# A change to a kernel

A Trainium2 kernel in raw Bass. Each change is traced through the code before it is run; then its result is given, and at the end why.

## The inputs

From the reference program:

~~~python
D_MODEL = 1024
BATCH = 1
SEQ = 256
DEPTH = 2
MIX_WIDTH = D_MODEL
SSD_HEADS = 8
SSD_HEAD_DIM = 64
SSD_INNER = SSD_HEADS * SSD_HEAD_DIM
SSD_GROUPS = 2
SSD_STATE = 128
SSD_CONV = 4
SSD_CHUNK = 256
SSD_XBC = SSD_INNER + 2 * SSD_GROUPS * SSD_STATE
SC_HEADS = 4
SC_HEAD_DIM = 64
SC_WIDTH = SC_HEADS * SC_HEAD_DIM
SC_CONV = 3
NSA_HEADS = 4
NSA_HEAD_DIM = 64
NSA_WIDTH = NSA_HEADS * NSA_HEAD_DIM
NSA_KV = NSA_HEAD_DIM
CMP_BLOCK = 32
CMP_STRIDE = 16
CMP_HIDDEN = 128
SEL_BLOCK = 64
SEL_TOPK = 16
SEL_LOCAL = 2
WINDOW = 512
Q_BLOCK = 128
ROPE_THETA = 10000.0
D_FF = 2752
FFN_CONV = 3
EPS = 1e-6
NEG = -1e30
FORCE = 1e9
IN_SIZES = (SSD_INNER, SSD_XBC, SSD_HEADS, SC_WIDTH, SC_WIDTH, SC_WIDTH, NSA_WIDTH,
            NSA_KV, NSA_KV, NSA_KV, NSA_KV, NSA_KV, NSA_KV, 3 * NSA_HEADS)
N_IN = sum(IN_SIZES)
GRID_W = 64
CTX_LEN = 256
N_MIXERS = 4
N_MOD = 9
D_FF_2 = 2816
ROPE_BASE = 10000.0
ROPE_DIM = 64
NEG_INF = -1e30
MLA_HEADS = 8
MLA_Q_RANK = 512
MLA_NOPE = 128
def setup_inputs(seed=0):
    out = dict(first_inputs(seed))
    for name, value in second_inputs(seed + 1).items():
        if name != "x":
            out[name + "_2"] = value
    return out
def setup_inputs(seed=0):
    import zlib
    import numpy as np
    out = dict(_drawn_inputs(seed))
    spreads = {}
    factors = {'ssd_d': 5.875,
     'ssd_norm_w': 3.509,
     'cmp_k_pos': 8.0,
     'cmp_v_pos': 8.0,
     'ffn_norm_w': 3.17,
     'ffn_conv_b': 3.16,
     'final_norm_w': 2.776,
     'mod_b_2': 2.872,
     'norm_g_2': 8.0,
     'final_norm_g_2': 2.802,
     'mla_q_norm_2': 8.0,
     'mla_kv_norm_2': 8.0,
     'swa_sink_2': 8.0}
    for name, (base, spread) in spreads.items():
        noise = np.random.default_rng([zlib.crc32(name.encode()), seed]).standard_normal(out[name].shape)
        drawn = base * np.exp(spread * noise) if base else spread * noise
        out[name] = jnp.asarray(drawn.astype(out[name].dtype))
    for name, factor in factors.items():
        out[name] = (out[name] * factor).astype(out[name].dtype)
    return out
~~~

## The kernel

This version passes the check below. Parts that the changes do not touch are left out, as marked.

~~~python
from contextlib import ExitStack
import concourse.bass as bass
import numpy as np
from concourse import mybir
F32 = mybir.dt.float32
F32R = mybir.dt.float32r
ALU = mybir.AluOpType
ACT = mybir.ActivationFunctionType
AXX = mybir.AxisListType.X
P = 128
DM = 1024
KD = DM // P
T = 256
EPS = 1e-6
NEG = -1e30
LAYERS = 2
HEADS, HDIM, GROUPS, STATE = 8, 64, 2, 128
# ... lines 18 to 23 left out
TM = HEADS + 64 + 64 + 12
U_KCVC, U_VCKC, U_KS, U_KW, U_Q, U_SCB, U_SCC, U_SCH, U_XBC, U_Z, U_TILES = 0, 1, 2, 3, 4, 6, 8, 10, 12, 20, 24
PAD = 3
UW = PAD + T
# ... lines 28 to 30 left out
RAW = 4
HALVES = 2
PANEL = 2048
# ... lines 34 to 50 left out
IN_ORDER = (0, 1, 3, 7, 8, 9, 10, 11, 12, 5, 6, 4)
IN_PANELS = len(IN_ORDER)
# ... lines 53 to 58 left out
SPLIT_AT = {}
# ... lines 60 to 65 left out
        SPLIT_AT[_at] = len(SPLIT_AT)
# ... lines 67 to 86 left out
FRONT = tuple(k * TM + T - TM for k in range(2, KD + 1, 2))
FRONT = tuple(zip((0,) + FRONT[:-1], FRONT))
FRONT_HALVES = ((0, FRONT[1][1]), (FRONT[1][1], FRONT[3][1]))
# ... lines 90 to 101 left out
def whole_norm(tiles, a=0, b=T):
# ... lines 103 to 107 left out
    out, at = {}, 0
# ... lines 109 to 112 left out
PARAMS, PARAM_W = table(
# ... lines 114 to 124 left out
        self.at = {}
    def take(self, name, n):
        base = self.at.get(name, 0)
        self.at[name] = base + n
        return base
# ... lines 130 to 152 left out
    at = KD * P if (name, n) == raws_of(name, 1)[-1] and name.endswith("_in") else 0
# ... lines 154 to 163 left out
def half_slot(name, n):
    return SPLIT_AT[name, n] % HALVES
def two_blocks(nc, xT, ctxT, params_d, consts_d, weights, out_d):
    ctx = ExitStack()
    with ctx:
        bytes_at = [nc.sbuf_base + 31 & ~31]
        def sb(name, shape, dt=F32, at=None):
            off = bytes_at[0] if at is None else at
            size = 4 * int(np.prod(shape[1:])) + 31 & ~31
            if at is None:
                bytes_at[0] += size
            assert off + size <= nc.sbuf_usable_end, name
            return nc.alloc_sbuf_tensor_at("sb_" + name, shape, dt, offset=off)
        sems = {}
        def S(name):
            if name not in sems:
                sems[name] = ctx.enter_context(nc.semaphore(name))
            return sems[name]
        raw = [sb(f"raw{s}", [P, PANEL]) for s in range(RAW)]
        w_hi = [sb(f"w_hi{s}", [P, PANEL], F32R) for s in range(HALVES)]
        w_lo = [sb(f"w_lo{s}", [P, PANEL], F32R) for s in range(HALVES)]
        res = sb("res", [P, KD, 2 * T])
        H = bytes_at[0]
        bytes_at[0] += 32768
        h_wide = [sb(f"h_{n}", [P, KD, 2 * T], F32R, at=H + 16384 * i) for i, n in enumerate(("hi", "lo"))]
        h_thin = [sb(f"hx_{n}", [P, KD, T], F32R, at=H + 8192 * i) for i, n in enumerate(("hi", "lo"))]
# ... lines 190 to 195 stand in the diff
        kvv = sb("kvv", [P, T], at=H + 28672)
        sct = sb("sct", [P, 2, T], at=H + 26624)
        M = bytes_at[0]
# ... lines 199 to 202 left out
        normed_f = sb("normed", [P, KD, 2 * T], at=M)
        first_squares = sb("first_squares", [P, KD, T], at=M + 16384)
        params = sb("params", [P, PARAM_W])
# ... lines 206 to 208 left out
        sq = sb("sq", [P, 2, 2 * T])
        sq_sum = sb("sq_sum", [P, 2 * T])
        eps = sb("eps", [P, 1])
        eps_squared = sb("eps_squared", [P, 1])
        first_gain = sb("first_gain", [P, KD])
# ... lines 214 to 219 stand in the diff
        sbS = sb("sbS", [P, 2, 512], at=A)
# ... lines 221 to 231 left out
        products = sb("products", [P, DM], at=A + 6144)
# ... lines 233 to 249 left out
        bank = [ctx.enter_context(nc.psum_tensor(f"bank{b}", [P, 512], F32)) for b in range(8)]
        def par(name, a=0, b=None):
            at, w = PARAMS[name]
            return params[:, at + a:at + (w if b is None else b)]
        def con(name, a=0, b=None):
            at, w = CONSTS[name]
            return consts[:, at + a:at + (w if b is None else b)]
# ... lines 257 to 261 left out
        U, at = region(0, U_TILES, UW)
        xc, at = region(at, 8, T)
        xdt, at = region(at, 2, INNER)
        yss = U[:, 0:4, PAD:UW]
        nsa_y = U[:, 4:6, PAD:UW]
        krq, at = region(at, 4, T)
        tm, at = region(at, 2, TM)
        acsT, at = region(at, T)
        nPCT, at = region(at, 2, P)
        lat_hi = sb("lat_hi", [P, 6, 512], F32R, at=M)
        lat_lo = [sb(f"lat_lo{i}", [P, 3, 512], F32R, at=H + 16384 * i + 10240) for i in range(2)]
        key_rope, at = region(6 * 512, 512)
# ... lines 274 to 284 left out
        sq_q, at = region(KD * 2 * T, 8, T)
        sq_qrot, at = region(at, 8, T)
        sq_k, at = region(at, SWA_KV, 512)
        sq_v, at = region(at, 4, T)
# ... lines 289 to 297 left out
        def h_of(N):
            return h_wide if N > T else h_thin
# ... lines 300 to 305 left out
        def mod(l, c, k, s):
            q = (l * N_MOD + c) * KD + k
            return modT[:, q, s:s + 1]
# ... lines 309 to 318 left out
        rstd_spread = bank[7][:, T:2 * T]
# ... lines 320 to 322 left out
        def in_bank(j):
            return bank[(j + 1) % 2 if j < 9 else 0]
# ... lines 325 to 332 left out
        def streams(n):
            return [(s, s * T) for s in range(n // T)]
        block = ctx.enter_context(nc.Block())
        @block.sync
        def _(sp):
            for q in (0, 2):
# ... lines 339 to 347 stand in the diff
                sp.wait_ge(S("raw_free"), k + 1)
                slot = raw_slot(name, n)
# ... lines 350 to 356 stand in the diff
            sp.wait_ge(S("stored"), 16 * (KD // 2))
# ... lines 358 to 374 left out
        def _(pe):
            tally = Tally()
            take = tally.take
            def mm(out, lhsT, rhs, start, stop):
                return nc.tensor.matmul(out, lhsT, rhs, start=start, stop=stop, skip_group_check=True)
            def mm3(out, w, x, start, stop):
                (wh, wl), (xh, xl) = w, x
                mm(out, wh, xh, start, False)
                mm(out, wh, xl, False, False)
                return mm(out, wl, xh, False, stop)
# ... lines 385 to 388 left out
            def panel(name, n):
                pe.wait_ge(S("raw_free"), RAW_AT[raws_of(name, n)[-1]] + 1 + RAW)
                slot = half_slot(name, n)
                return w_hi[slot], w_lo[slot]
# ... lines 393 to 405 left out
            def both(pair, *index):
                return tuple(x[index] for x in pair)
            def cols(w, a, n=P):
                return both(w, slice(None), slice(a, a + n))
# ... lines 410 to 422 left out
            def keep_clock(n):
                for _ in range(n):
                    mm(bank[1][:, 0:P], inv[512][:, :], inv[256][:, :], True, True)
            def sum_tokens(squares, start, stop):
                for b in range(2):
                    last = mm(token_sum(b), squares[:, b * P:(b + 1) * P], inv[1024][:, 0:4], start and b == 0, stop)
                return last
            def spread_rstd(i):
                pe.wait_ge(S("rstd_ready"), i + 1)
# ... lines 432 to 437 stand in the diff
                c = take("rms_done", 1)
                pe.wait_ge(S("rms_done"), c)
                pe.wait_ge(S("norm_sq"), b + KD - 1)
                pe.wait_ge(S("sq_added"), a + KD - 2)
# ... lines 442 to 474 left out
                def ready(k=K - 1):
                    pe.wait_ge(S("norm_split"), b + (k + 1) * per)
# ... lines 477 to 479 left out
                def ready(s, k=KD - 1):
                    pe.wait_ge(S("norm_split"), b + order.index(s) * KD + k + 1)
# ... lines 482 to 653 left out
            def mixers(l):
# ... lines 655 to 694 stand in the diff
                    o = in_bank(1)[:, t * T:(t + 1) * T]
# ... lines 696 to 699 left out
                    if t == 0:
                        panel(L + "_in", IN_ORDER[1])
# ... lines 702 to 716 stand in the diff
                            last.then_inc(S("panels_used"), 1)
                in_steps(32, 56)
                pe.wait_ge(S("consts_in"), 16)
                pe.wait_ge(S("in_evac"), e + 3)
# ... lines 721 to 895 left out
                last.then_inc(S("norm_sum"), 1)
                flips(3)
                pe.wait_ge(S("head_rstd_ready"), l + 1)
                for b in range(2):
                    last = mm(head_rstd[:, b * P:(b + 1) * P], rstd[:, b:b + 1].to_broadcast([P, P]), ident, True, True)
# ... lines 901 to 907 stand in the diff
                pe.wait_ge(S("nsa_out"), n0 + 4)
                for n in (2, 3):
                    ws[n] = panel(L + "_out", n)
                    if n == 3:
# ... lines 912 to 938 stand in the diff
# ... lines 939 to 1184 left out
        def _(act):
            take = Tally().take
            def run(out, in_, func, **kw):
                return nc.scalar.activation(out, in_, func, **kw)
            def panel_done(name, n):
                act.wait_ge(S("panels_used"), SPLIT_AT[name, n] + 1)
# ... lines 1191 to 1206 left out
                    def ahead():
                        if n < begun:
                            pass
                        elif n + 2 < count:
                            high(name, n + 2)
                        elif after and (n == count - 2 or not defer):
                            high(after, n + 2 - count)
# ... lines 1214 to 1222 left out
            def root_by_token(n):
                act.wait_ge(S("norm_sum"), n)
                sums = bank[7][:, 0:8].rearrange("p (b c) -> p b c", b=2)[:, :, 0]
                run(rstd[:, 0:2], sums, ACT.Sqrt, bias=eps[:, :]).then_inc(S("rms_done"), 1)
# ... lines 1227 to 1238 left out
            def second_high(i):
# ... lines 1240 to 1247 left out
                else:
                    if half == 0:
                        act.wait_ge(S(f"landed{raw_slot('l1_in', 2)}"), landed_value("l1_in", 2))
                    ks = slice(half * KD // 2, (half + 1) * KD // 2)
                    last = run(split_part("l1_in", 2, w_hi[s])[:, :, ks, :],
                               landed_part("l1_in", 2, raw[raw_slot("l1_in", 2)])[:, :, ks, :], ACT.Copy)
                    if half:
                        last.then_inc(S("high"), 1)
            def res_square(N, layers=False):
                run(root_warm[:, :], eps[:, :], ACT.Sqrt)
                b = take("res_done", KD)
# ... lines 1259 to 1273 stand in the diff
                a = take("sq_added", KD - 3)
                c = take("norm_sum", 2)
# ... lines 1276 to 1291 left out
            def enter(after, tools, shift, first=True, x_done=None, c_half=None):
# ... lines 1293 to 1324 left out
                for n in range(KD, 2 * KD):
# ... lines 1326 to 1367 stand in the diff
                def body(n, ahead):
# ... lines 1369 to 1509 left out
            def mixers(l):
                L = f"l{l}"
# ... lines 1512 to 1536 stand in the diff
                def silu_xbc(t):
                    act.wait_ge(S("xbc_conv"), x + t + 1)
                    run(xc[:, t, :], xc[:, t, :], ACT.Silu).then_inc(S("xbc_ready"), 1)
                def condition(i):
                    if l == 0:
                        rows = cond[:, :, :].rearrange("p s (q k) -> p s q k", k=KD)
                        act.wait_ge(S("cond_spread"), i + 1)
                        for j in range(4):
                            k, s = divmod(4 * i + j, 2)
# ... lines 1546 to 1553 stand in the diff
                        run(gate[:, :, :], tm[:, :, 136:148], ACT.Exp, scale=-1.0).then_inc(S("dt_exp"), 1)
                        run(ea[:, :], par(f"a_log{l}"), ACT.Exp).then_inc(S("dt_exp"), 1)
                act.wait_ge(S("raw_free"), RAW_AT[L + "_cmp", 1] + 1 + RAW)
                run(hid_parts[:, :], bank[6][:, 0:P], ACT.Copy).then_inc(S("hid_copied"), 1)
# ... lines 1558 to 1560 left out
# ... lines 1561 to 1573 stand in the diff
                evacuate(8)
# ... lines 1575 to 1577 left out
                def ssd_gap(t):
# ... lines 1579 to 1581 left out
                    for h2 in range(2):
                        hh, p, src = 2 * t + h2, decays[t % 2], bank[2 + 2 * (t % 2) + h2]
# ... lines 1584 to 1632 left out
# ... lines 1633 to 1639 stand in the diff
# ... lines 1640 to 1648 left out
# ... lines 1649 to 1655 stand in the diff
                copies(3)
                for i in range(2):
                    act.wait_ge(S("sc_ready"), 2 * l + i + 1)
                    run(h_thin[0][:, 4 + i, :], sct[:, i, :], ACT.Copy).then_inc(S("mix_high"), 1)
                high_y = take("ssd_scaled", 4)
                for k in range(4):
                    act.wait_ge(S("ssd_scaled"), high_y + k + 1)
                    run(h_thin[0][:, k, :], yss[:, k, :], ACT.Copy).then_inc(S("ssd_high"), 1)
                out(3)
# ... lines 1665 to 1680 stand in the diff
            ffn2_wide("m0a", "mla_down", (0, 3))
# ... lines 1682 to 1830 left out
        def _(dve):
# ... lines 1832 to 1834 left out
            def panel_done(name, n):
                dve.wait_ge(S("panels_used"), SPLIT_AT[name, n] + 1)
# ... lines 1837 to 1843 left out
            def front_low(name, i):
                if i == 0 and name == "l0_in":
                    dve.wait_ge(S("front_high"), 2)
                else:
                    dve.wait_ge(S("high"), SPLIT_AT[name, 0] + 1)
                if i:
                    dve.wait_ge(S("raw_free"), RAW_AT[name, 0] + RAW)
                s, at = half_slot(name, 0), slice(*FRONT_HALVES[i])
                V.tensor_tensor(w_lo[s][:, at], raw[raw_slot(name, 0)][:, at], w_hi[s][:, at].bitcast(F32),
                                ALU.subtract).then_inc(S("raw_free" if i else "front_low"), 1)
# ... lines 1854 to 1889 left out
                    def ahead():
                        if n + 2 < count:
                            low(name, n + 2)
                        elif after == "l1_in":
                            front_low(after, n + 2 - count)
                        elif after and (n == count - 2 or not defer):
                            low(after, n + 2 - count)
                        if n < count - 1 or not defer:
                            chunks(name, n)
# ... lines 1899 to 1906 left out
            def rms(K, N):
                c = take("rms_done", 1)
                dve.wait_ge(S("rms_done"), c + 1)
                link(V.reciprocal(rstd[:, 0:N], rstd[:, 0:N]))
            def rms_by_token(i):
                c = take("rms_done", 1)
# ... lines 1913 to 1931 stand in the diff
                    ins = V.tensor_tensor(lo, f, hi.bitcast(F32), ALU.subtract)
                else:
                    ins = V.scalar_tensor_tensor(lo, f, shift, hi.bitcast(F32), ALU.add, ALU.subtract)
                ins.then_inc(S("norm_split"), 1)
# ... lines 1936 to 2021 left out
            def down(name, N, after, gate_of=None, last=True):
                per = 2 * T // N
                def body(n, ahead):
                    if n % per == per - 1:
                        m = n // per
                        panel_done(name, n)
                        if pair_tile_of(name, m):
                            low_half = bank[4 + m % 2][:, T:2 * T]
                            link(V.scalar_tensor_tensor(res[:, m, 0:T], low_half, mod(*gate_of, m, 0), res[:, m, 0:T],
# ... lines 2031 to 2036 stand in the diff
# ... lines 2037 to 2177 left out
                def raw_low(k):
                    dve.wait_ge(S("norm_high"), b + k + 1)
                    hi, lo = (x[:, 0:T] for x in raw_of(k, gate_of))
                    V.scalar_tensor_tensor(lo, res[:, k, 0:T], gain(k), hi.bitcast(F32), ALU.mult,
                                           ALU.subtract).then_inc(S("norm_split"), 1)
# ... lines 2183 to 2243 left out
            def rope(out, x, rot, cos, sin, n, sem, work):
# ... lines 2245 to 2249 left out
                link(V.tensor_tensor(x2, x, c, ALU.mult))
# ... lines 2251 to 2263 stand in the diff
                if l:
# ... lines 2265 to 2272 left out
                def dt_biased():
                    dve.wait_ge(S("in_evac"), e + 1)
                    b2 = par(f"dt_bias{l}").unsqueeze(1).to_broadcast([P, 2, HEADS])
                    link(V.tensor_tensor(x.rearrange("p (b h) -> p b h", b=2), tm[:, :, 0:HEADS], b2, ALU.add))
                    V.scalar_tensor_tensor(dtw[:, 0, :], x, -1.0, x, ALU.mult, ALU.max).then_inc(S("dt_raw"), 1)
                def dt_soft():
# ... lines 2279 to 2293 left out
                    link(V.tensor_scalar(gate[:, :, :], gate[:, :, :], 1.0, None, ALU.add))
# ... lines 2295 to 2302 stand in the diff
                    link(V.tensor_tensor(xs, x, cos, ALU.mult))
                    return rs, xs
                def queries():
                    rs, xs = turned(U[:, U_Q:U_Q + 2, PAD:UW], 3)
# ... lines 2307 to 2312 stand in the diff
                        parts = ident.rearrange("p (c j n) -> p c j n", c=2, j=2)
                        V.memset(kc[:, :, :], 0.0)
                        V.tensor_tensor(pick[:, :, :], parts[:, :, 0, 0:N_CMP], parts[:, :, 1, 0:N_CMP], ALU.add)
# ... lines 2316 to 2323 stand in the diff
                    for c, kv in enumerate((kvr, kvv)):
# ... lines 2325 to 2339 left out
                def short_conv(t):
# ... lines 2341 to 2360 stand in the diff
                    mod_part("l1_in", IN_ORDER[1], 0)
# ... lines 2362 to 2370 stand in the diff
                conv(3)
# ... lines 2372 to 2376 left out
# ... lines 2377 to 2387 stand in the diff
                    V.tensor_copy(kc[rows, h2, :], bank[6][rows, 160:160 + N_CMP])
# ... lines 2389 to 2399 stand in the diff
                keep = con("cmp_keep").rearrange("p (b t) -> p b t", b=2)
# ... lines 2401 to 2474 left out
                out(1)
# ... lines 2476 to 2481 stand in the diff
                maxes(2)
# ... lines 2483 to 2485 left out
                maxes(3)
# ... lines 2487 to 2492 stand in the diff
                dve.wait_ge(S("rms_done"), roots + 1)
                V.reciprocal(rstd[:, 0:2], rstd[:, 0:2]).then_inc(S("head_rstd_ready"), 1)
# ... lines 2495 to 2503 left out
                for k in range(4):
                    dve.wait_ge(S("ssd_high"), y2 + k + 1)
                    V.tensor_tensor(h_thin[1][:, k, :], yss[:, k, :], h_thin[0][:, k, :].bitcast(F32),
                                    ALU.subtract).then_inc(S("mixed"), 1)
# ... lines 2508 to 2520 stand in the diff
            ffn2_wide("m0a", 0, 2, "mla_down", (0, 3))
# ... lines 2522 to 2679 left out
def tiles_of(w):
    K, M = w.shape
# ... lines 2682 to 2701 left out
        at, w = CONSTS[name]
# ... lines 2703 to 2718 left out
        put("cos" + name, np.tile(np.cos(ang), (4, 1)))
# ... lines 2720 to 2734 left out
    par = np.zeros((P, PARAM_W), np.float32)
    def put(name, v):
        at, w = PARAMS[name]
# ... lines 2738 to 2748 left out
        z, xbc, dt, scb, scc, sch, q, kc, vc, ks, vs, kw, vw, g = np.split(wi, cuts[:-1], axis=1)
# ... lines 2750 to 2819 left out
    for name, count, width, _ in STREAM:
# ... lines 2821 to 2829 left out
~~~

## The check

Each version is built for the chip and then run in the instruction-level simulator with its race detector on. The run must end, and the outputs must be finite and agree with the reference within bounds. A version can fail by a data race, a semaphore race, a deadlock, NaN or inf, wrong values, a read of memory that it has not written, or a refusal by the build. The simulator fills memory that was never written with NaN and refuses most reads of bytes that still belong to an earlier tile.

## Change 1, to the kernel above

~~~diff
--- before.py
+++ after.py
@@ -190,6 +190,7 @@
         raw_in = [sb(f"raw_{n}", [P, KD - 1, RAW_W], F32R, at=H + 16384 + 7232 * i) for i, n in enumerate(("hi", "lo"))]
         ropet = sb("ropet", [P, 2, 2 * T], at=H + 16384)
         cbT = sb("cbT", [P, GROUPS, 384], at=H + 20480)
+        turns = sb("turns", [P, 2, T], at=H + 20480)
         tpos = sb("tpos", [P, CMP_BLOCK * N_CMP + 20], at=H + 23552)
         tpos_of = tpos[:, 0:CMP_BLOCK * N_CMP].rearrange("p (c i n) -> p c i n", c=2, i=CMP_BLOCK // 2)
         kvr = sb("kvr", [P, T], at=H + 25600)
@@ -214,6 +215,7 @@
         root_warm = sb("root_warm", [P, 1])
         gate_shift = sb("gate_shift", [P, 2])
         rstd = sb("rstd", [P, 2 * T])
+        rstd_of, rstd_squared = rstd[:, T:2 * T], sq_sum[:, T:2 * T]
         inv = {n: sb(f"inv{n}", [P, P]) for n in (1024, 512, 256)}
         A = bytes_at[0]
         bytes_at[0] += 12288
@@ -339,9 +341,9 @@
                 sp.dma_start(res[:, 2 * q:2 * q + 2, 0:T], xT[:, 2 * q:2 * q + 2, :]).then_inc(S(f"x_in{q}"), 16)
             sp.sem_inc(S("raw_free"), RAW)
             for k, (name, n, width) in enumerate(ORDER):
-                if (name, n) == ("l0_in", 1):
+                if (name, n) == ("l0_in", IN_ORDER[3]):
                     sp.dma_start(params[:, KD:PARAM_W], params_d[:, KD:PARAM_W]).then_inc(S("params_in"), 16)
-                if (name, n) == ("l0_in", IN_ORDER[2]):
+                if (name, n) == ("l0_in", IN_ORDER[4]):
                     sp.dma_start(consts[:, P:CONST_W], consts_d[:, P:CONST_W]).then_inc(S("consts_in"), 16)
                 if (name, n) == ("l0_out", 0):
                     sp.dma_start(res[:, :, T:2 * T], ctxT).then_inc(S("ctx_in"), 16)
@@ -350,7 +352,10 @@
                 src = weights[name][n]
                 if name == "mod":
                     src = weights[name][n * P:(n + 1) * P].rearrange("q p k -> q (p k)")
-                sp.dma_start(raw[slot][:, 0:width], src[:, 0:width]).then_inc(S(f"landed{slot}"), 16)
+                begin = FRONT_HALVES[0][1] if k == 0 else 0
+                if begin:
+                    sp.dma_start(raw[slot][:, 0:begin], src[:, 0:begin]).then_inc(S("front_landed"), 16)
+                sp.dma_start(raw[slot][:, begin:width], src[:, begin:width]).then_inc(S(f"landed{slot}"), 16)
             for i in range(KD // 2):
                 sp.wait_ge(S("final_out"), 2 * i + 2)
                 sp.dma_start(out_d[:, 2 * i:2 * i + 2, :], normed_f[:, 2 * i:2 * i + 2, 0:T]).then_inc(S("stored"), 16)
@@ -432,6 +437,23 @@
                 for b in range(2):
                     last = mm(rstd_spread[:, b * P:(b + 1) * P], rstd[:, b:b + 1].to_broadcast([P, P]), ident, True, True)
                 last.then_inc(S("rstd_spread"), 1)
+            def first_sums():
+                for p in range(3):
+                    pe.wait_ge(S("first_added"), p + 1)
+                    sum_tokens(first_squares[:, 2 * p, :], p == 0, False)
+                pe.wait_ge(S("first_sq"), KD)
+                sum_tokens(first_squares[:, KD - 2, :], False, False)
+                sum_tokens(first_squares[:, KD - 1, :], False, True).then_inc(S("norm_sum"), 1)
+                take("rms_done", 1)
+            def token_sums():
+                b = take("norm_sq", KD)
+                a = take("sq_added", KD - 2)
+                c = take("rms_done", 1)
+                pe.wait_ge(S("rms_done"), c)
+                pe.wait_ge(S("sq_added"), a + KD - 2)
+                pe.wait_ge(S("norm_sq"), b + KD)
+                sum_tokens(sq_sum, True, False)
+                sum_tokens(sq[:, 1, :], False, True).then_inc(S("norm_sum"), 1)
             def norm_by_token(i, busy):
                 b = take("norm_sq", KD)
                 a = take("sq_added", KD - 2)
@@ -655,40 +677,34 @@
                 L = f"l{l}"
                 ready = split_input(T)
                 h = h_thin
-                e = take("in_evac", IN_PANELS)
-                scaled = KD * l
-                keep_clock(1 if l else 2)
-                for n, products in ((1, 2), (2, 2 if l else 1), (3, 1)):
-                    pe.wait_ge(S("norm_scaled"), scaled + n)
-                    keep_clock(products)
+                e = take("in_evac", 10)
+                q = take("in_scaled", 8)
+                front_high, front_low = w_hi[half_slot(L + "_in", 0)], w_lo[half_slot(L + "_in", 0)]
+                if l:
+                    pe.wait_ge(S("high"), SPLIT_AT[L + "_in", 0] + 1)
+                for k in range(KD):
+                    if l == 0 and k < KD - 2:
+                        pe.wait_ge(S("front_high"), k // 2 + 1)
+                    elif l == 0:
+                        pe.wait_ge(S("high"), 1)
+                    ready(k)
+                    for tb in range(2):
+                        o, x = bank[2 + tb][:, 0:T], both(h, slice(None), k, slice(tb * P, (tb + 1) * P))
+                        mm(o, x[0], front_high[:, k * TM:k * TM + T], k == 0, False)
+                        mm(o, x[1], front_high[:, k * TM:k * TM + T], False, False)
+                for k in range(KD):
+                    if l == 0 and k == 0:
+                        pe.wait_ge(S("front_low"), 1)
+                    if k == (0 if l else KD // 2):
+                        panel(L + "_in", 0)
+                    for tb in range(2):
+                        last = mm(bank[2 + tb][:, 0:T], h[0][:, k, tb * P:(tb + 1) * P],
+                                  front_low[:, k * TM:k * TM + T], False, k == KD - 1)
+                last.then_inc(S("panels_used"), 1)
                 if l == 0:
-                    front_high, front_low = w_hi[half_slot(L + "_in", 0)], w_lo[half_slot(L + "_in", 0)]
-                    for k in range(KD):
-                        if k < KD - 2:
-                            pe.wait_ge(S("front_high"), k // 2 + 1)
-                        else:
-                            pe.wait_ge(S("high"), 1)
-                        ready(k)
-                        for tb in range(2):
-                            o, x = bank[2 + tb][:, 0:T], both(h, slice(None), k, slice(tb * P, (tb + 1) * P))
-                            mm(o, x[0], front_high[:, k * TM:k * TM + T], k == 0, False)
-                            mm(o, x[1], front_high[:, k * TM:k * TM + T], False, False)
-                    for k in range(KD):
-                        if k == 0:
-                            pe.wait_ge(S("front_low"), 1)
-                        if k == KD // 2:
-                            panel(L + "_in", 0)
-                        for tb in range(2):
-                            last = mm(bank[2 + tb][:, 0:T], h[0][:, k, tb * P:(tb + 1) * P],
-                                      front_low[:, k * TM:k * TM + T], False, k == KD - 1)
+                    first_sums()
                 else:
-                    w = panel(L + "_in", 0)
-                    for k in range(KD):
-                        ready(k)
-                        for tb in range(2):
-                            last = mm3(bank[2 + tb][:, 0:T], both(h, slice(None), k, slice(tb * P, (tb + 1) * P)),
-                                       cols(w, k * TM, T), k == 0, k == KD - 1)
-                last.then_inc(S("panels_used"), 1)
+                    token_sums()
                 slot = half_slot(L + "_in", IN_ORDER[1])
                 pe.wait_ge(S("high"), SPLIT_AT[L + "_in", IN_ORDER[1]] + 1)
                 for t in range(2):
@@ -702,15 +718,24 @@
                     for k in range(KD):
                         at = (t * KD + k) * P
                         last = mm(o, w_lo[slot][:, at:at + P], h[0][:, k, :], False, k == KD - 1)
+                    if t == 0:
+                        if l == 0:
+                            pe.wait_ge(S("ident_in"), 16)
+                        spread_rstd(l)
                 last.then_inc(S("panels_used"), 1)
                 held = {}
+                def taken(i):
+                    if 3 <= i < 10 or i == 11:
+                        pe.wait_ge(S("in_scaled"), q + (i - 2 if i < 10 else 8))
+                    else:
+                        pe.wait_ge(S("in_evac"), e + min(i, 9) + 1)
                 def in_steps(a, b):
                     for i in range(a, b):
                         j, t, k = i // 16, i // 8 % 2, i % 8
                         if t == k == 0:
                             held[0] = panel(L + "_in", IN_ORDER[j])
                             if j >= 3:
-                                pe.wait_ge(S("in_evac"), e + (j if j > 9 else j - 1))
+                                taken(j - 1 if j > 9 else j - 2)
                         last = mm3(in_bank(j)[:, t * T:(t + 1) * T], cols(held[0], (t * KD + k) * P),
                                    both(h, slice(None), k), k == 0, k == KD - 1)
                         if t and k == KD - 1:
@@ -901,7 +926,7 @@
                 last.then_inc(S("head_rstd_spread"), 1)
                 product(3)
                 ws[0] = panel(L + "_out", 0)
-                pe.wait_ge(S("in_evac"), e + IN_PANELS)
+                taken(11)
                 out_part(0, MIXED)
                 ws[1] = panel(L + "_out", 1)
                 out_part(1, MIXED)
@@ -912,27 +937,13 @@
                         pe.wait_ge(S("res_done"), r + 2)
                     out_part(n, MIXED)
             pe.wait_ge(S("fills"), 5)
-            keep_clock(10)
-            for p in range(3):
-                pe.wait_ge(S("first_added"), p + 1)
-                sum_tokens(first_squares[:, 2 * p, :], p == 0, False)
-                keep_clock(2 if p < 2 else 1)
-            pe.wait_ge(S("first_sq"), KD - 1)
-            sum_tokens(first_squares[:, KD - 2, :], False, False)
-            pe.wait_ge(S("first_sq"), KD)
-            sum_tokens(first_squares[:, KD - 1, :], False, True).then_inc(S("norm_sum"), 1)
-            take("rms_done", 1)
-            keep_clock(2)
-            pe.wait_ge(S("ident_in"), 16)
-            spread_rstd(0)
+            keep_clock(14)
             for l in range(LAYERS):
                 mixers(l)
                 ffn1_raw(l)
                 if l == LAYERS - 1:
                     norm(KD, T, 1024, at=T)
                 down(f"l{l}_down", T, take("ff_mid", FF1_TILES))
-                if l < LAYERS - 1:
-                    norm_by_token(l + 1, 1)
             sums = ffn2_wide("m0a", first_norm(), order=(1, 0), sums_at=2)
             h = h_wide
             first_panels("mla_down", (0, 1), stream_input((0, 1)), sums)
@@ -1259,15 +1270,18 @@
                 c = take("norm_sum", 0)
                 one, _ = square_apart(KD, lambda k: res[:, k, 0:N], N, 7)
                 def tile(k):
+                    if layers and k == KD - 1:
+                        second_high(0)
                     act.wait_ge(S("res_done"), b + k + 1)
+                    if layers:
+                        run(h_thin[0][:, k, :], res[:, k, 0:T], ACT.Identity,
+                            scale=par("attn_norm1", k, k + 1)).then_inc(S("norm_high"), 1)
                     one(k)
-                    if k == KD - 1:
-                        if layers:
-                            second_high(0)
+                    if k == KD - 1 and layers:
+                        for i in range(1, 4):
+                            second_high(i)
+                    elif k == KD - 1:
                         root_by_token(c + 1)
-                        if layers:
-                            second_high(1)
-                            second_high(2)
                 return tile
             def square_by_stream():
                 run(root_warm[:, :], eps[:, :], ACT.Sqrt)
@@ -1326,42 +1340,15 @@
                     if n == KD and c_half:
                         c_half()
                     tile(n)
-            def high_input(N, shift=None, K=KD, between=None):
-                b = take("norm_scaled", K * (N // T))
-                h = h_of(N)[0]
-                n = 0
-                for k in range(K):
-                    for s, at in streams(N):
-                        n += 1
-                        act.wait_ge(S("norm_scaled"), b + n)
-                        if shift:
-                            last = run(h[:, k, at:at + T], normed_f[:, k, at:at + T], ACT.Identity,
-                                       bias=mod(*shift, k, s))
-                        else:
-                            last = run(h[:, k, at:at + T], normed_f[:, k, at:at + T], ACT.Copy)
-                        last.then_inc(S("norm_high"), 1)
-                        if between and n == 3:
-                            between()
             def first_input():
-                b = take("norm_scaled", KD)
                 slot, s = raw_slot("l0_in", 0), half_slot("l0_in", 0)
-                def front(i):
+                for i in range(4):
                     if i == 0:
+                        act.wait_ge(S("front_landed"), 16)
+                    if i == 2:
                         act.wait_ge(S(f"landed{slot}"), landed_value("l0_in", 0))
                     at = slice(*FRONT[i])
                     run(w_hi[s][:, at], raw[slot][:, at], ACT.Copy).then_inc(S("front_high" if i < 3 else "high"), 1)
-                def tiles(*ks):
-                    for k in ks:
-                        act.wait_ge(S("norm_scaled"), b + k + 1)
-                        run(h_thin[0][:, k, :], normed_f[:, k, 0:T], ACT.Copy).then_inc(S("norm_high"), 1)
-                front(0)
-                tiles(0)
-                front(1)
-                tiles(1, 2)
-                front(2)
-                tiles(3, 4)
-                front(3)
-                tiles(5, 6, 7)
             def down(name, N, after=None, last=True, begun=0):
                 per = 2 * T // N
                 tile = res_square(N, after == "l1_in") if last else take("res_done", KD)
@@ -1512,25 +1499,34 @@
                 if l == 0:
                     first_input()
                     high("l0_in", 1)
-                else:
-                    high_input(T, between=lambda: second_high(3))
-                e = take("in_evac", IN_PANELS)
+                    take("norm_sum", 1)
+                root_by_token(take("norm_sum", 0))
+                q = take("in_scaled", 8)
+                e = take("in_evac", 10)
                 x = take("xbc_conv", 8)
                 def evacuate(j):
                     n = IN_ORDER[j]
-                    panel_done(L + "_in", n)
                     src = in_bank(j)[:, :].rearrange("p (a t) -> p a t", a=2)
+                    u = U[:, 2 * n - 2:2 * n, PAD:UW]
+                    if 3 <= j < 9:
+                        act.wait_ge(S("in_scaled"), q + j - 2)
+                    else:
+                        panel_done(L + "_in", n)
                     if j == 0:
+                        act.wait_ge(S("rstd_ready"), l + 1)
                         for tb in range(2):
-                            last = run(tm[:, tb, :], bank[2 + tb][:, 0:TM], ACT.Copy)
+                            last = run(tm[:, tb, :], bank[2 + tb][:, 0:TM], ACT.Identity, scale=rstd[:, tb:tb + 1])
                     elif j == 1:
                         last = run(U[:, U_KCVC:U_KS + 1:2, PAD:UW], src, ACT.Copy)
+                    elif j in (7, 8):
+                        last = run(u, u, ACT.Silu)
+                    elif j in (2, 10):
+                        last = run(u, src, ACT.Copy)
                     else:
-                        last = run(U[:, 2 * n - 2:2 * n, PAD:UW], src, ACT.Silu if j in (7, 8) else ACT.Copy)
-                    for t in range(2) if 3 <= j < 7 else ():
-                        q = 2 * (j - 3) + t
-                        last = run(xc[:, q, :], src[:, t, :], ACT.Identity, scale=par(f"conv_w{l}", 4 * q + 3, 4 * q + 4),
-                                   bias=par(f"conv_b{l}", q, q + 1))
+                        for t in range(2):
+                            p = 2 * (j - 3) + t
+                            last = run(xc[:, p, :], u[:, t, :], ACT.Identity, scale=par(f"conv_w{l}", 4 * p + 3, 4 * p + 4),
+                                       bias=par(f"conv_b{l}", p, p + 1))
                     last.then_inc(S("in_evac"), 1)
                 def ahead(j):
                     high(*((L + "_in", IN_ORDER[j + 2]) if j + 2 < IN_PANELS else (L + "_out", j + 2 - IN_PANELS)))
@@ -1546,8 +1542,12 @@
                             last = run(rows[:, s, :, k], bank[7][:, j * P:(j + 1) * P], ACT.Silu, scale=float(DM))
                         last.then_inc(S("cond_act"), 1)
                 for j in range(6):
-                    evacuate(j)
-                    ahead(j)
+                    if j in (1, 2):
+                        evacuate(j)
+                        ahead(j)
+                    else:
+                        ahead(j)
+                        evacuate(j)
                     if j == 1:
                         act.wait_ge(S("dt_raw"), l + 1)
                         run(dtw[:, 1, :], dtw[:, 0, :], ACT.Exp, scale=-1.0).then_inc(S("dt_exp"), 1)
@@ -1561,13 +1561,13 @@
                 for t in range(4):
                     silu_xbc(t)
                 condition(0)
+                ahead(6)
                 evacuate(6)
-                ahead(6)
                 silu_xbc(4)
                 silu_xbc(5)
                 condition(1)
+                ahead(7)
                 evacuate(7)
-                ahead(7)
                 silu_xbc(6)
                 silu_xbc(7)
                 condition(2)
@@ -1633,7 +1633,6 @@
                 ahead(8)
                 ssd_gap(2)
                 ssd_exp(2)
-                evacuate(9)
                 ssd_gap(3)
                 ssd_exp(3)
                 ahead(9)
@@ -1649,7 +1648,6 @@
                 out(1)
                 copies(2)
                 run(root_warm[:, :], eps[:, :], ACT.Sqrt)
-                evacuate(11)
                 out(2)
                 nsa_high(0)
                 root_y()
@@ -1665,16 +1663,15 @@
                 nsa_high(1)
                 ahead(11)
                 project_raw(L + "_out", L + "_up", lambda k: par(f"ffn_norm{l}", k, k + 1))
+            act.dma_start(params[:, 0:KD], params_d[:, 0:KD]).then_inc(S("gain_in"), 16)
             for q in (1, 3):
                 act.dma_start(res[:, 2 * q:2 * q + 2, 0:T], xT[:, 2 * q:2 * q + 2, :]).then_inc(S(f"x_in{q}"), 16)
-            act.dma_start(params[:, 0:KD], params_d[:, 0:KD]).then_inc(S("gain_in"), 16)
             act.dma_start(consts[:, 0:P], consts_d[:, 0:P]).then_inc(S("ident_in"), 16)
             act.wait_ge(S("fills"), 5)
             run(root_warm[:, :], eps[:, :], ACT.Sqrt)
             for k in range(KD):
                 act.wait_ge(S(f"x_in{k // 2}"), 16)
                 run(first_squares[:, k, :], res[:, k, 0:T], ACT.Square).then_inc(S("first_sq"), 1)
-            root_by_token(take("norm_sum", 1) + 1)
             for l in range(LAYERS):
                 mixers(l)
                 ffn1(l, f"l{l + 1}_in" if l + 1 < LAYERS else "m0a_up0")
@@ -1913,19 +1910,28 @@
                 dve.wait_ge(S("rms_done"), c + 1)
                 V.reciprocal(rstd[:, 0:2], rstd[:, 0:2]).then_inc(S("rstd_ready"), 1)
                 dve.wait_ge(S("rstd_spread"), i + 1)
-            def low_input(i, gain, shift=None):
-                rms_by_token(i)
-                b = take("norm_high", KD)
-                done = take("norm_split", KD) + KD
-                for n in range(KD + 2):
+            def raw_low(l, k):
+                V.scalar_tensor_tensor(h_thin[1][:, k, :], res[:, k, 0:T], par(f"attn_norm{l}", k, k + 1),
+                                       h_thin[0][:, k, :].bitcast(F32), ALU.mult, ALU.subtract).then_inc(S("norm_split"), 1)
+            def first_input():
+                dve.wait_ge(S("gain_in"), 16)
+                for n in range(KD + 1):
                     if n < KD:
-                        V.scalar_tensor_tensor(normed_f[:, n, 0:T], res[:, n, 0:T], gain(n), rstd_spread, ALU.mult,
-                                               ALU.mult).then_inc(S("norm_scaled"), 1)
-                    if n >= 2:
-                        k = n - 2
-                        dve.wait_ge(S("norm_high"), b + k + 1)
-                        input_low(normed_f[:, k, 0:T], h_thin, k, slice(0, T), shift and mod(*shift, k, 0))
-                return done
+                        dve.wait_ge(S(f"x_in{n // 2}"), 16)
+                        V.tensor_scalar(h_thin[0][:, n, :], res[:, n, 0:T], par("attn_norm0", n, n + 1), None,
+                                        ALU.mult).then_inc(S("first_high"), 1)
+                    if n:
+                        dve.wait_ge(S("first_high"), n)
+                        raw_low(0, n - 1)
+                front_low("l0_in", 0)
+                front_low("l0_in", 1)
+                for p in range(3):
+                    dve.wait_ge(S("first_sq"), 2 * p + 2)
+                    out = first_squares[:, 2 * p, :]
+                    V.tensor_tensor(out, out, first_squares[:, 2 * p + 1, :], ALU.add).then_inc(S("first_added"), 1)
+            def second_input(k):
+                dve.wait_ge(S("norm_high"), take("norm_high", 1) + 1)
+                raw_low(1, k)
             def input_low(f, h, k, at, shift):
                 hi, lo = (x[:, k, at] for x in h)
                 if shift is None:
@@ -2031,6 +2037,8 @@
                                                         ALU.mult, ALU.add))
                         add_tile(m, N, gate_of)
                     ahead()
+                    if after == "l1_in" and n % per == per - 1 and n >= per:
+                        second_input(m - 1)
                 sweep(name, KD * per, body, after, defer=last)
             def ffn1(l, after):
                 name = f"l{l}"
@@ -2251,13 +2259,16 @@
                 V.tensor_tensor(out, r, x2, ALU.add).then_inc(S(sem), 1)
                 dve.wait_ge(S(sem), take(sem, 1) + 1)
             def mixers(l):
-                split_done = low_input(l, lambda k: par(f"attn_norm{l}", k, k + 1))
+                split_done = take("norm_split", KD) + KD
                 if l == 0:
-                    front_low("l0_in", 0)
-                    front_low("l0_in", 1)
-                    dve.wait_ge(S("params_in"), 16)
+                    first_input()
+                else:
+                    second_input(KD - 1)
                 low(f"l{l}_in", 1)
-                e = take("in_evac", IN_PANELS)
+                e, scaled = take("in_evac", 10), take("in_scaled", 8)
+                roots = take("rms_done", 1)
+                dve.wait_ge(S("rms_done"), roots + 1)
+                V.reciprocal(rstd[:, 0:2], rstd[:, 0:2]).then_inc(S("rstd_ready"), 1)
                 dve.wait_ge(S("norm_split"), split_done)
                 V.memset(tpos[:, CMP_BLOCK * N_CMP:], 0.0)
                 link(V.memset(U[:, U_SCC:U_Z, 0:PAD], 0.0))
@@ -2295,8 +2306,8 @@
                     link(V.reciprocal(gate[:, :, :], gate[:, :, :]))
                 def turned(x, bank_at):
                     r = bank[bank_at][:, :].rearrange("p (a t) -> p a t", a=2)
-                    sin = con("sin1").unsqueeze(1).to_broadcast([P, 2, T])
-                    cos = con("cos1").unsqueeze(1).to_broadcast([P, 2, T])
+                    sin = turns[:, 0, :].unsqueeze(1).to_broadcast([P, 2, T])
+                    cos = turns[:, 1, :].unsqueeze(1).to_broadcast([P, 2, T])
                     rs = ropet[:, 0, :].rearrange("p (a t) -> p a t", a=2)
                     xs = ropet[:, 1, :].rearrange("p (a t) -> p a t", a=2)
                     V.tensor_tensor(rs, r, sin, ALU.mult)
@@ -2307,6 +2318,8 @@
                     link(V.tensor_tensor(krq[:, 2:4, :], rs, xs, ALU.add))
                 def keys():
                     dve.wait_ge(S("consts_in"), 16)
+                    V.tensor_tensor(turns[:, 0, :], con("sin1"), rstd_of, ALU.mult)
+                    link(V.tensor_tensor(turns[:, 1, :], con("cos1"), rstd_of, ALU.mult))
                     dve.wait_ge(S("rotated"), l + 1)
                     rs, xs = turned(U[:, U_KCVC:U_KS + 1:2, PAD:UW], 2)
                     if l == 0:
@@ -2316,8 +2329,9 @@
                     low_rows, high_rows = halves
                     V.tensor_tensor(kvr[low_rows, :], rs[low_rows, 0, :], xs[low_rows, 0, :], ALU.add)
                     V.tensor_tensor(kvr[high_rows, 0:T - 1], rs[low_rows, 0, 1:T], xs[low_rows, 0, 1:T], ALU.add)
-                    V.tensor_copy(kvv[low_rows, :], U[high_rows, U_KCVC, PAD:UW])
-                    V.tensor_copy(kvv[high_rows, 0:T - 1], U[high_rows, U_KCVC, PAD + 1:UW])
+                    V.tensor_tensor(kvv[low_rows, :], U[high_rows, U_KCVC, PAD:UW], rstd_of[high_rows, :], ALU.mult)
+                    V.tensor_tensor(kvv[high_rows, 0:T - 1], U[high_rows, U_KCVC, PAD + 1:UW], rstd_of[high_rows, 1:T],
+                                    ALU.mult)
                     V.tensor_tensor(krq[:, 0, :], rs[:, 1, :], xs[:, 1, :], ALU.add)
                     V.tensor_tensor(krq[low_rows, 1, :], rs[high_rows, 1, :], xs[high_rows, 1, :], ALU.add)
                     link(V.tensor_tensor(krq[high_rows, 1, :], rs[low_rows, 1, :], xs[low_rows, 1, :], ALU.add))
@@ -2341,20 +2355,32 @@
                     cc = U[:, U_SCC + t, :]
                     w = par(f"sc_w{l}", 3 * t, 3 * t + 3)
                     o = sct[:, t, :]
-                    dve.wait_ge(S("in_evac"), e + 11)
+                    dve.wait_ge(S("in_evac"), e + 10)
                     link(V.tensor_tensor(cc[:, PAD:UW], cc[:, PAD:UW], U[:, U_SCH + t, PAD:UW], ALU.mult))
                     link(V.tensor_scalar(o, cc[:, 3:3 + T], w[:, 2:3], None, ALU.mult))
                     link(V.scalar_tensor_tensor(o, cc[:, 2:2 + T], w[:, 1:2], o, ALU.mult, ALU.add))
                     link(V.scalar_tensor_tensor(o, cc[:, 1:1 + T], w[:, 0:1], o, ALU.mult, ALU.add))
                 def short_gate(t):
-                    dve.wait_ge(S("in_evac"), e + IN_PANELS)
                     V.tensor_tensor(sct[:, t, :], sct[:, t, :], U[:, U_SCB + t, PAD:UW], ALU.mult).then_inc(S("sc_ready"), 1)
+                def spread_in():
+                    dve.wait_ge(S("rstd_spread"), l + 1)
+                    link(V.tensor_copy(rstd_of, rstd_spread))
+                    V.tensor_tensor(rstd_squared, rstd_of, rstd_of, ALU.mult)
+                def scale_in(j):
+                    n = IN_ORDER[j]
+                    panel_done(f"l{l}_in", n)
+                    x = (rstd_squared if j == 9 else rstd_of).unsqueeze(1).to_broadcast([P, 2, T])
+                    V.tensor_tensor(U[:, 2 * n - 2:2 * n, PAD:UW], in_bank(j)[:, :].rearrange("p (a t) -> p a t", a=2), x,
+                                    ALU.mult).then_inc(S("in_scaled"), 1)
                 def in_low(j):
                     low(f"l{l}_in", IN_ORDER[j])
-                dt_biased()
                 in_low(2)
                 if l:
                     mod_part("l1_in", IN_ORDER[0], 1)
+                else:
+                    dve.wait_ge(S("params_in"), 16)
+                dt_biased()
+                spread_in()
                 in_low(3)
                 dt_soft()
                 if l:
@@ -2362,9 +2388,11 @@
                     mod_part("l1_in", IN_ORDER[1], 1)
                 in_low(4)
                 keys()
+                scale_in(3)
                 in_low(5)
                 queries()
                 conv(0)
+                scale_in(4)
                 in_low(6)
                 conv(1)
                 conv(2)
@@ -2377,11 +2405,13 @@
                 last.then_inc(S("acs_ready"), 1)
                 if l == 0:
                     conditions(0, 4)
+                scale_in(5)
                 in_low(7)
                 if l == 0:
                     conditions(4, 8)
                 conv(4)
                 conv(5)
+                scale_in(6)
                 ck = take("cmp_kv", 1)
                 dve.wait_ge(S("cmp_kv"), ck + 1)
                 for h2, rows in enumerate(halves):
@@ -2389,11 +2419,13 @@
                 V.tensor_copy(vc[:, :], bank[6][0:N_CMP, 192:256]).then_inc(S("kv_ready"), 1)
                 if l == 0:
                     conditions(8, 12)
+                scale_in(7)
                 in_low(8)
                 conv(6)
                 conv(7)
                 if l == 0:
                     conditions(12, 16)
+                scale_in(8)
                 d, n0 = 4 * l, 4 * l
                 causal = con("causal").rearrange("p (b t) -> p b t", b=2)
                 cadd = con("cmp_add").rearrange("p (b t) -> p b t", b=2)
@@ -2476,6 +2508,7 @@
                 if l:
                     probs(0)
                 mats(3)
+                scale_in(9)
                 out(2)
                 maxes(1)
                 out(3)
@@ -2487,6 +2520,7 @@
                 short_conv(0)
                 short_conv(1)
                 probs(3)
+                scale_in(11)
                 low(f"l{l}_out", 0)
                 mixed_low(2)
                 roots = take("rms_done", 1)
@@ -2508,13 +2542,6 @@
                 mixed_low(3)
                 low(f"l{l}_out", 1)
                 project_raw(f"l{l}_out", f"l{l}_up", lambda k: par(f"ffn_norm{l}", k, k + 1), at=out_bank)
-            for p in range(3):
-                dve.wait_ge(S("first_sq"), 2 * p + 2)
-                out = first_squares[:, 2 * p, :]
-                V.tensor_tensor(out, out, first_squares[:, 2 * p + 1, :], ALU.add).then_inc(S("first_added"), 1)
-            dve.wait_ge(S("gain_in"), 16)
-            for q in range(KD // 2):
-                dve.wait_ge(S(f"x_in{q}"), 16)
             for l in range(LAYERS):
                 mixers(l)
                 ffn1(l, f"l{l + 1}_in" if l + 1 < LAYERS else "m0a_up0")
~~~

### Trace

1. Hunks in order.
- `turns` [P,2,T] at H+20480, aliasing `cbT`. `rstd_of`, `rstd_squared` are the upper halves of `rstd` and `sq_sum`.
- SP: params and consts DMAs move two panels later. Panel 0 is split at column 700, with `front_landed`.
- PE: new `first_sums` and `token_sums` (bank 7, columns 0 to 7). Front products take raw input, `spread_rstd(l)` sits inside panel j=1, and `taken` replaces the `in_evac` waits.
- ACT: `res_square` writes `h_thin[0]` from `res`. `second_high` is moved, `high_input` is gone, and evacuation is split with `in_scaled`. `evacuate(9)` and `evacuate(11)` are removed.
- DVE: `raw_low`, `first_input`, `second_input`, `spread_in`, `scale_in`, rope with `turns`, and `kvv` scaled.

2. Is the algebra right? Raw x*g is projected, and each column must gain rstd once. `tm` gets `scale=rstd[:, tb:tb + 1]`, token on partitions. j=3..8 get `rstd_of`. j=1 and j=2 stay raw, but `turned` uses sin and cos times rstd, and `kvv` multiplies by `rstd_of`, shifted by one in the high half as its data is. j=9 is n=5, U tiles 8,9 (SCC), scaled by the square. j=10 is n=6, tiles 10,11 (SCH), copied raw. `cc * SCH` thus carries rstd squared, the required product. j=11 is SCB, scaled once. Values agree.

3. Counts. `in_evac` rises for j=0..8 and 10: ten, with j=10 tenth, and `short_conv` waits `e + 10`. `in_scaled` rises for j=3..8 (1..6), j=9 (7) and j=11 (8). PE j=3 uses bank 0, last held by j=1: `taken(1)` is e+2. j=5 follows j=3: q+1. j=8 follows j=6: q+4. j=9 follows j=7 in bank 0: q+5. j=10 follows j=9: q+7. j=11 follows j=10: e+min(10,9)+1 = e+10. The output waits `taken(11)`, q+8. All match.

4. First panel. FRONT ends are 404, 700, 996, 1292. Copies 0 and 1 read below 700 and wait `front_landed`; copy 2 waits the rest. PE tile k reads to k*148+256: k=1 gives 404, k=7 gives 1292. DVE half 0 waits `front_high` 2. Closed.

5. Same-engine hazard in DVE `first_input`: tile n-1 of `h_thin[0]` is written with an increment, and `dve.wait_ge(S("first_high"), n)` precedes `raw_low(0, n - 1)`. `x_in` covers each pair and `gain_in` the gain. In `keys` the second `turns` write is linked, covering the first on the in-order engine.

6. Start of layer 0 as a cycle? ACT squares, then front copies, `high("l0_in", 1)`, then waits `norm_sum` 1. DVE does its first tiles, both front lows and the sums, then `low(…, 1)`, then waits `rms_done`. PE does the front, then `first_sums`, raising `norm_sum`. Nothing waits backward. PE meets `rstd_ready` after t=0 of panel 1, whose low precedes the reciprocal on DVE. `take("norm_sum", 1)` followed by `take("norm_sum", 0)` gives 1. Good.

7. `first_squares` lies at M+16384..24576 and U covers M..24864. The pad memset writes U tiles 8..19. It now follows the DVE wait on `rms_done`, which follows ACT's root, which follows the PE sums that read the squares. No overlap in time.

8. Bank 7. `spread_rstd` writes columns 256 to 511, and the token sums were read before `rstd_ready`. DVE copies the spread in `spread_in`. Could PE rewrite bank 7 first? PE step i=48 needs panel j=3, whose low comes after `spread_in` on DVE; before that only the second half of j=1 runs, in bank 0, and j=2, in bank 1. Condition rows come later still.

9. Params and consts. At layer 0 DVE waits `params_in` before `dt_biased`. ACT's `a_log` follows `dt_raw`, and its conv weights follow `in_scaled`. The sine and cosine wait `consts_in`. The left-out lines between the memset and `dt_biased` might use params; nothing printed does.

10. `turns` occupies H+20480..22528, inside `cbT`. Its last reader is `queries`, ended by a link, before `conv(4)`. `cbT` presumably depends on the B and C tiles; its write is not printed. `ropet` ends at H+20480, so there is no overlap.

11. Scaling loop cycle? ACT `ahead(3)` precedes `evacuate(3)`, so the high of j=5 exists for DVE's `in_low(5)`. `scale_in(3)` comes before it, then `conv(0)` awaits evacuation 3. j=4: `scale_in(4)` precedes `in_low(6)`, and ACT's `ahead(4)` precedes `evacuate(4)`. j=6: `condition(0)` needs DVE `conditions(0, 4)`, issued before `scale_in(5)` and `scale_in(6)`. The `cmp_kv` wait follows `scale_in(6)`. ACT copies `hid_parts` after evacuation 5; a DVE wait on it before `scale_in(5)` would close a cycle, but none is printed. The PE order around j=9 to 11 is left out.

12. Layer 1 entry. ACT writes `h_thin[0]` tile k after `res_done`. DVE `second_input(m - 1)` waits `norm_high` one at a time, with the eighth in `mixers(1)`. PE reads through `ready(k)`. Does `l0_down` still read `h_thin`? The place of the ff mid tiles is left out. `token_sums` waits six adds and eight squares: seven squares summed, the last in `sq[:, 1, :]`.

13. `second_high(0)` now stands before the wait on the last `res_done`. It writes the `w_hi` slot of the second l1 panel, which has the parity of the last down panel (n=15). Does it wait for that panel? Its opening lines are left out. Likewise `ahead(j)` now precedes any `panel_done(j)` for most j, and `ahead(9)` lost `evacuate(9)`; the safety is in `high`, also left out. The printed lines neither prove nor refute a race.

14. `short_gate` lost its wait. SCB is written by `scale_in(11)` on the same engine, with the low, `mixed_low(2)` and a reciprocal between. SCC from `scale_in(9)` has the max and output work before `short_conv`. `scale_in` reads one PSUM operand and one SBUF operand, which is legal; the two SBUF inputs of `kvv` both start at partition 64.

15. Weighing: the printed counts, banks and scales agree, and no printed line fails. The riskiest new access that printed lines do close is the bank 7 spread read, closed by `spread_in()` before `in_low(3)`. The residual risk is a race through the moved `second_high(0)`, then a cycle around the left-out PE order. The forecast is a pass.

Verdict before the run: it passes the check (chance of passing: 71 in 100).

### Result

The version failed with a data race.

~~~text
RaceCondition: Single-core race (core 0)
WRITE(sb_hx_hi_60) without proper synchronization with prior op READ(sb_hx_hi_60) which is PE instruction #749, but this WRITE is only synchronized with PE instructions through #740.
Prior Instruction I-2078 :  PE Matmult out=[dt.float32@bank0_set+256:[[512, 128], [1, 256]]] in=[dt.float32r@sb_hx_hi_60_set+1536:[[2048, 128], [1, 256]], dt.float32r@sb_w_lo1_56_set+1792:[[2048, 128], [1, 128]]] start_tensor_calc=False stop_tensor_calc=False tile_size=(128, 128) tile_position=(0, 0) 
Current Instruction I-16346 : ACT Activation wait:S[nsa_out]>=2 out=[dt.float32r@sb_hx_hi_60_set+1536:[[2048, 128], [1, 256]]] in=[dt.float32@sb_mid_72_set+1039:[[11264, 128], [1, 256]], 0, 1, 0] func=ActivationFunctionType.Copy  update:S[mix_high]++1
~~~

## Trying a fix

ACT I-16346 copies U tile 4 (`sb_mid` offset 4*259+3 = 1039) into `h_thin[0]` tile 6 (offset 1536), the write of `nsa_high(0)`. The prior reader, PE #749, is the third product of `mm3` in `in_steps` at t=1, k=6: weights at (8+6)*128 = 1792, bank 0 from column 256. Panels 9 and 11 both fit that address; panel 9 precedes panel 10, which ACT's evacuation awaits, so it is likely panel 11. ACT is ordered only through PE #740. `nsa_out` counts attention results, not this panel. The change moved the evacuation to `scale_in(11)` on DVE, and deleting ACT's `evacuate(11)` also deleted its `panel_done`. ACT must await the panel before its first overwrite. Waiting directly before `nsa_high(0)` covers every later mix copy too, and DVE's `mixed_low` follows `mix_high`.

~~~diff
--- before.py
+++ after.py
@@ -1650,4 +1650,5 @@
                 run(root_warm[:, :], eps[:, :], ACT.Sqrt)
                 out(2)
+                panel_done(L + "_in", IN_ORDER[11])
                 nsa_high(0)
                 root_y()
~~~

The wait orders every panel 11 read before ACT overwrites `h_thin[0]`. It raises no count and takes no space. The deleted `evacuate(11)` made the same wait before `out(2)`, and PE needs only the tenth `in_evac` for this panel, so a new cycle is unlikely. `scale_in(11)` stays on DVE. What remains is a second fault that the first hid, chiefly the earlier `second_high(0)` or the layer 1 entry, whose guards are not printed. Chance of passing: 77 in 100.

The patched version failed with a data race.

~~~text
RaceCondition: Single-core race (core 0)
READ(sb_mid_72) without proper synchronization with prior op WRITE(sb_mid_72) which is DVE instruction #262, but this READ is only synchronized with DVE instructions through #255.
Prior Instruction I-19309 : DVE TensorTensor wait:S[panels_used]>=12 out=[dt.float32@sb_mid_72_set+1557:[[11264, 128], [259, 2], [1, 256]]] in=[dt.float32@bank0_set:[[512, 128], [1, 512]], dt.float32@sb_rstd_86_set+256:[[512, 128], [0, 2], [1, 256]]] op=AluOpType.mult  update:S[in_scaled]++1
Current Instruction I-19317 : DVE TensorTensor out=[dt.float32@sb_sct_70_set:[[512, 128], [1, 256]]] in=[dt.float32@sb_sct_70_set:[[512, 128], [1, 256]], dt.float32@sb_mid_72_set+1557:[[11264, 128], [1, 256]]] op=AluOpType.mult  update:S[sc_ready]++1
~~~

### A second try, on top of the first

The first try's fault is gone: the `sb_hx_hi` race is no longer reported, and a second one that it hid now shows, which trace step 14 judged safe. DVE I-19309, instruction #262, is `scale_in(11)`: it waits `panels_used` 12 and writes U tiles 6 and 7 from 6*259+3 = 1557. I-19317 is `short_gate(0)`, reading tile 6 while ordered on its own engine only through #255. The intervening instructions do not prove completion. The change deleted the `in_evac` wait in `short_gate` when the producer moved from ACT to DVE, and put none in its place. The gate needs `in_scaled` at `scaled + 8`: six counts for j=3..8, one for j=9, one for j=11. `short_conv` needs no such cure: its tenth `in_evac` follows panel 10, whose PE start awaited the seventh `in_scaled`.

~~~diff
--- before.py
+++ after.py
@@ -2363,4 +2363,5 @@
                     link(V.scalar_tensor_tensor(o, cc[:, 1:1 + T], w[:, 0:1], o, ALU.mult, ALU.add))
                 def short_gate(t):
+                    dve.wait_ge(S("in_scaled"), scaled + 8)
                     V.tensor_tensor(sct[:, t, :], sct[:, t, :], U[:, U_SCB + t, PAD:UW], ALU.mult).then_inc(S("sc_ready"), 1)
                 def spread_in():
~~~

The wait counts the increment of `scale_in(11)` itself, so both gates read completed U tiles. `scaled` is 0 and then 8, so the waits are 8 and 16, and the producer is issued earlier on the same queue: no cycle arises. Later increments come after the waits. The risk left is another hidden fault, most likely at the layer 1 entry around `second_high(0)`, which the run may not yet have reached. Chance of passing: 77 in 100.

The patched version passed the check.

The run passed with both waits, so no further race hid behind them, at layer 1 either; it was not run on a chip. The patch cures both faults and gives up only the freedom to start `nsa_high(0)` before the last panel's reads end. Lines left out decide whether the first wait would end before `out(2)`, where the deleted one stood. The second was never run without the first. Two corrections: "PE needs only the tenth `in_evac`" leaves out the `raw_free` wait in `panel`. Address and bank also fit panels 1, 3, 5 and 7, and the place of ACT's evacuation of panel 10 was guessed. The old PE wait bears the guess out: before panel 11 it asked for `e + 11`, so `evacuate(10)` had to stand ahead of the deleted `evacuate(11)`, and the unordered read is panel 11's.

## Why change 1 failed

The Trainium skill's "Trainium Architecture — The Big Picture" gives the first rule: engines run in parallel, and unsynced access to one memory is a real hazard. Before the change `evacuate(11)` began with `panel_done(L + "_in", n)` on ACT, ahead of `nsa_high(0)`; the one in `scale_in(11)` holds DVE only.

The second rule is in its "VectorE: DVE Perf Modes": the pipeline flush between two Vector instructions does not make a read after a write on the same engine safe, and a semaphore does. Before the change `short_gate` waited for `e + IN_PANELS`, which counted ACT's evacuation of the same tiles.

A chip could feed the matmul mixed data at the first fault. At the second the gate has no guarantee of fresh data, but the same page reports that one intervening Vector instruction removed the stale reads it measured, and several stand between here, so a stale read is less certain. Neither was tried on a chip.

The trace in hindsight. Step 1 listed "`evacuate(9)` and `evacuate(11)` are removed", but no step asked what else the wait in `evacuate(11)` guarded. Step 13 followed only `evacuate(9)`, and step 3 checked bank reuse, not reuse of `h_thin`. The printed code had part of it: `in_steps` reads `both(h, slice(None), k)` for every panel, and `nsa_high(0)`, whose definition is left out, follows the deleted line on ACT. The copies of tiles 4 and 5 wait for `sc_ready`, which follows DVE's `scale_in(11)`; `nsa_high(0)` has no such chain.

Step 14 closed `short_gate` and `short_conv` on intervening work, naming no wait. For `short_conv` the real order is `taken(9)`, q+7, before PE fills j=10, whose evacuation gives `e + 10`. For `short_gate` nothing took the place of the deleted wait, and the run after the first try reported exactly that read. A sign was printed: DVE's `mixers` takes `scaled`, and no printed line of the failing version uses it.

Step 15's "no printed line fails" was therefore false. The fear it named first, the moved `second_high(0)`, did not come true: the patched version passes with that line where the change put it.

To carry over. When an evacuation moves to another engine, take each wait it carried and list every later read or write on the old engine, including writes to the matmul's input tiles, that relied on it. Then see that each reader of the moved result is ordered after it by a wait, on the new count or on one that itself follows that count; this holds even where writer and reader share an engine, though an explicit drain serves there too.
